# A change to a kernel

A Trainium2 kernel in raw Bass. Each change is traced through the code before it is run; then its result is given, and at the end why.

## The inputs

From the reference program:

~~~python
D_MODEL = 1024
BATCH = 1
SEQ = 1024
DEPTH = 2
HEAD_DIM = 64
GRID_W = 64
RMS_EPS = 1e-6
NEG = -1e30
A_HEADS = 8
B_HEADS = 8
DILATED_BRANCHES = ((128, 1), (512, 4), (2048, 16))
WIN_BLOCK = 128
NA_ROWS = 8
NA_COLS = 16
C_HEADS = 16
Q_LORA = 384
KV_LORA = 128
QK_NOPE = 64
QK_ROPE = 32
V_DIM = 64
ROPE_THETA = 10000.0
Q_BLOCK = 128
T5_BUCKETS = 32
T5_MAX_DIST = 1024
T5_HEADS = max(A_HEADS, C_HEADS)
D_FF = -(-8 * D_MODEL // (3 * 256)) * 256
N_EVEN = (DEPTH + 1) // 2
N_ODD = DEPTH // 2
kernel_name = "hybrid_dilated_natten_mla_encoder"
_drawn_inputs = setup_inputs
def setup_inputs(seed: int = 0) -> dict:
    key = jax.random.key(seed)
    ks = jax.random.split(key, 20)
    f32 = jnp.float32
    def w(k, shape, fan_in):
        return jax.random.normal(k, shape, f32) * (fan_in ** -0.5)
    def gain(k, shape):
        return 1.0 + 0.01 * jax.random.normal(k, shape, f32)
    mix_a_b = (A_HEADS + B_HEADS) * HEAD_DIM
    return {
        "x": jax.random.normal(ks[0], (BATCH, SEQ, D_MODEL), f32),
        "t5_table": 0.1 * jax.random.normal(ks[1], (T5_BUCKETS, T5_HEADS), f32),
        "attn_norm": gain(ks[2], (DEPTH, D_MODEL)),
        "ffn_norm": gain(ks[3], (DEPTH, D_MODEL)),
        "even_w_in": w(ks[4], (N_EVEN, D_MODEL, 3 * mix_a_b), D_MODEL),
        "na_rpb": 0.1 * jax.random.normal(ks[5], (N_EVEN, B_HEADS, 2 * NA_ROWS - 1, 2 * NA_COLS - 1), f32),
        "even_w_out": w(ks[6], (N_EVEN, mix_a_b, D_MODEL), mix_a_b),
        "odd_w_in": w(ks[7], (N_ODD, D_MODEL, Q_LORA + KV_LORA + QK_ROPE), D_MODEL),
        "mla_q_norm": gain(ks[8], (N_ODD, Q_LORA)),
        "mla_w_uq": w(ks[9], (N_ODD, Q_LORA, C_HEADS * (QK_NOPE + QK_ROPE)), Q_LORA),
        "mla_kv_norm": gain(ks[10], (N_ODD, KV_LORA)),
        "mla_w_uk": w(ks[11], (N_ODD, KV_LORA, C_HEADS * QK_NOPE), KV_LORA),
        "mla_w_uv": w(ks[12], (N_ODD, KV_LORA, C_HEADS * V_DIM), KV_LORA),
        "odd_w_out": w(ks[13], (N_ODD, C_HEADS * V_DIM, D_MODEL), C_HEADS * V_DIM),
        "ffn_w_gate": w(ks[14], (DEPTH, D_MODEL, D_FF), D_MODEL),
        "ffn_w_up": w(ks[15], (DEPTH, D_MODEL, D_FF), D_MODEL),
        "ffn_w_down": w(ks[16], (DEPTH, D_FF, D_MODEL), D_FF),
        "final_norm": gain(ks[17], (D_MODEL,)),
    }
def setup_inputs(seed=0):
    import zlib
    import numpy as np
    out = dict(_drawn_inputs(seed))
    spreads = {}
    factors = {'t5_table': 4.676,
     'attn_norm': 8.0,
     'ffn_norm': 5.646,
     'na_rpb': 4.706,
     'mla_q_norm': 8.0,
     'mla_kv_norm': 8.0,
     'final_norm': 5.748}
    for name, (base, spread) in spreads.items():
        noise = np.random.default_rng([zlib.crc32(name.encode()), seed]).standard_normal(out[name].shape)
        drawn = base * np.exp(spread * noise) if base else spread * noise
        out[name] = __import__('jax').numpy.asarray(drawn.astype(out[name].dtype))
    for name, factor in factors.items():
        out[name] = (out[name] * factor).astype(out[name].dtype)
    return out
~~~

## The kernel

This version passes the check below. Parts that the changes do not touch are left out, as marked.

~~~python
from contextlib import ExitStack
import concourse.bass as bass
from concourse import mybir
F32 = mybir.dt.float32
F32R = mybir.dt.float32r
ALU = mybir.AluOpType
ACT = mybir.ActivationFunctionType
P = 128
SEQ = 1024
DM = 1024
KT = DM // P
HALF = SEQ // 2
QB = SEQ // P
HD = 64
# ... lines 15 to 18 left out
QT, KVT, ROPE = 3, 1, 32
UQ = HD + ROPE
C_SCALE = float(UQ) ** -0.5
EPS = 1e-6
GRID = 64
NROW = 14
PADW = 128
BIG = 3.0e38
TW = SEQ + SEQ - P
REL = 2 * SEQ
NSTEP = 2 * QB
# ... lines 30 to 32 left out
TB_A = NSB * SEQ
TB_B = NSB * BW
OFF_B = TB_B + 2 * 2 * NROW * GRID
MASK_B = OFF_B + NROW * GRID
SIN = TB_A + 2 * TW
# ... lines 38 to 86 left out
def at(phase, sem, n, it=0, per=0):
    unit = 16 if sem in DMAS else 1
    v = (BASE[phase].get(sem, 0) + n) * unit
    return v if per == 0 else it * (per * unit) + v
def flipped(ap):
    return ap.rearrange("p (b c) -> p b c", c=P)[:, :, ::-1]
def blocks(ap):
    return ap.rearrange("p (b c) -> p b c", c=P)
def build(nc, x, t5, gains, w_even, rpb, w_even_out, w_odd, w_uq, w_uk, w_uv, w_odd_out, w_gate, w_up,
          w_down, eye, flip, onehot, cos, sin, mask_b, out):
    ctx = ExitStack()
    with ctx:
        def sb(name, shape, dt):
            return ctx.enter_context(nc.sbuf_tensor(name, shape, dt))
        xT = sb("xT", [P, KT * SEQ], F32)
        stage = sb("stage", [P, 2, KT * P], F32)
        row = sb("row", [P, SEQ], F32)
        rstd = sb("rstd", [P, SEQ], F32)
        hT = sb("hT", [P, 2, KT, SEQ], F32R)
        W = sb("W", [P, 3, 2, KT * P], F32R)
# ... lines 107 to 119 left out
        x3 = xT[:, :].rearrange("p (j t) -> p j t", j=KT)
# ... lines 121 to 123 left out
        def score(t, w):
            return xT[:, t % NSB * w:(t % NSB + 1) * w]
        psS = [ctx.enter_context(nc.psum_tensor(f"psS{b}", [P, SEQ], F32)) for b in range(2)]
        psD = [ctx.enter_context(nc.psum_tensor(f"psD{b}", [P, HALF], F32)) for b in range(4)]
# ... lines 128 to 131 left out
        offs = nc.dram_tensor("offs", (8 * 15, PADW), F32, kind="Internal").ap()
        names = sorted({k for _, d in PHASES for k in d}
                       | {"const", "setup", "passed", "xl0", "xl1", "xl2", "xl3", "scr", "toh"})
        S = {k: ctx.enter_context(nc.semaphore("s_" + k)) for k in names}
# ... lines 136 to 138 left out
        def whalf(w, s, k, c=P, n=P, off=0):
            return W[:, w, s, off + k * c:off + k * c + n]
        def latent_ops(e):
            q = [qk[:, 4 * e, :], qk[:, 4 * e + 1, :]]
            return q + ([qk[:, 2, :], qk[:, 3, :]] if e == 0 else [hT[:, 0, 4, :], hT[:, 1, 4, :]])
        block = ctx.enter_context(nc.Block())
        @block.sync
        def _(sp):
            sp.dma_start(xT[0:33, ONEHOT:ONEHOT + REL], onehot[:, :]).then_inc(S["toh"], 16)
# ... lines 148 to 153 left out
            sp.dma_start(xT[0:32, T5E:T5E + 16], t5[:, :]).then_inc(S["toh"], 16)
            sp.dma_start(xT[0:120, PADT + 48:PADT + 79], rpb[:, :]).then_inc(S["toh"], 16)
            sp.wait_ge(S["toh"], 48)
            sp.dma_start(offs[:, :], xT[0:120, PADT:PADT + PADW]).then_inc(S["scr"], 16)
            sp.wait_ge(S["tc"], at("load", "tc", 6))
            sp.dma_start(rel_a[:, :], xT[0:8, VREL:VREL + REL]).then_inc(S["scr"], 16)
            sp.dma_start(rel_c[:, :], xT[32:48, VREL:VREL + REL]).then_inc(S["scr"], 16)
# ... lines 161 to 164 left out
            def load(ph, n, src, it=0, per=0):
                sp.wait_ge(S["ws"], at(ph, "ws", n - 1, it, per))
                plain(sp)
                k, c = src.shape[1], src.shape[2]
                sp.dma_start(stage[:, n % 2, 0:k * c].rearrange("p (k c) -> p k c", k=k), src)\
                    .then_inc(S[f"st{n % 2}"], 16)
            def even_pair(ph, it, p, col):
                for c, first in enumerate((8 * HD, 0, 16 * HD)):
                    w = w_even[:, bass.ds(it * (2 * P) + (col + p * P + first), P)]
                    load(ph, 3 * p + c, w.rearrange("(k p) c -> p k c", p=P), it, 6)
            def rel_table(rel, e, head):
                plain(sp)
                src = bass.AP(tensor=rel.tensor, offset=head * REL, ap=[[1, P], [1, TW]])
                sp.dma_start(xT[:, TB_A + e * TW:TB_A + (e + 1) * TW], src).then_inc(S[f"tb{e}"], 16)
            sp.wait_ge(S["scr"], 48)
            sp.wait_ge(S["pk"], at("load", "pk", 1))
            sp.wait_ge(S["nl"], at("norm_a0", "nl", 16))
            with sp.Fori(0, 2, 1) as it:
                for p in range(2):
                    even_pair("attn_a", it, p, 0)
# ... lines 185 to 195 stand in the diff
                        for d in range(2):
                            src = bass.AP(tensor=offs.tensor,
                                          offset=it * (4 * 15 * PADW) + ((2 * p + e) * 15 + d) * PADW,
                                          ap=[[1, GRID], [PADW, NROW], [1, GRID]])
                            dst = xT[d * GRID:(d + 1) * GRID, OFF_B:OFF_B + NROW * GRID]
                            sp.dma_start(dst.rearrange("p (r c) -> p r c", c=GRID), src)\
                                .then_inc(S["of"], 16)
            def proj_weights(ph, w):
                sp.wait_ge(S["ws"], at(ph, "ws", 0))
                if ph == "proj_1":
                    sp.wait_ge(S["rp"], at(ph, "rp", 0))
                with sp.Fori(0, 4, 1) as it:
                    for n in range(2):
                        src = w[:, bass.ds(it * (2 * P) + n * P, P)]
                        load(ph, n, src.rearrange("(k p) c -> p k c", p=P), it, 2)
            def ffn_weights(ph, layer):
                with sp.Fori(0, NFF, 1) as it:
                    n = 0
                    for f in range(2):
                        for w in (w_gate, w_up):
                            src = w[layer, :, bass.ds(it * (2 * P) + f * P, P)]
                            load(ph, n, src.rearrange("(k p) c -> p k c", p=P), it, 6)
                            n += 1
                    for f in range(2):
                        src = w_down[layer, bass.ds(it * (2 * P) + f * P, P), :]
# ... lines 221 to 227 left out
            sp.wait_ge(S["pk"], at("norm_a1", "pk", 1))
            sp.wait_ge(S["nl"], at("norm_a1", "nl", 16))
            sp.wait_ge(S["ws"], at("attn_c", "ws", -1))
            sp.dma_start(cos_t, cos[:, :]).then_inc(S["cs"], 16)
            sp.dma_start(xT[:, SIN:SIN + SEQ], sin[:, :]).then_inc(S["cs"], 16)
            sp.wait_ge(S["kr_lo"], at("latent", "kr_lo", 2))
            uq = w_uq.rearrange("(k p) (h c) -> k p h c", p=P, c=UQ)
            with sp.Fori(0, NC_PAIRS, 1) as it:
                sp.wait_ge(S["ws"], at("attn_c", "ws", 0, it, 1))
                plain(sp)
                for k in range(QT):
                    sp.dma_start(stage[:, 0, k * P:(k + 1) * P].rearrange("p (h c) -> p h c", h=2),
                                 uq[k, :, bass.ds(it * 2, 2), 0:HD]).then_inc(S["st0"], 16)
                    o = QT * P + k * 2 * ROPE
                    sp.dma_start(stage[:, 0, o:o + 2 * ROPE].rearrange("p (h c) -> p h c", h=2),
                                 uq[k, :, bass.ds(it * 2, 2), HD:UQ]).then_inc(S["st0"], 16)
# ... lines 244 to 247 left out
                for e in range(2):
                    sp.wait_ge(S["red"], at("attn_c", "red", 8 * e - 8, it, 16))
# ... lines 250 to 258 left out
        def _(pool):
            for k, v in PRIME.items():
                pool.sem_inc(S[k], v * (16 if k in DMAS else 1))
            pool.memset(xT[0:33, T5E:T5E + 16], 1.0).then_inc(S["setup"], 1)
            pool.memset(xT[0:120, PADT:PADT + PADW], 0.0).then_inc(S["setup"], 1)
            pool.memset(ones[:, :], 1.0).then_inc(S["setup"], 1)
            pool.memset(eps[:, :], EPS).then_inc(S["setup"], 1)
            def split(ph, n, w, free, it=0, per=0, cols=KT * P, dmas=1, buf=None):
# ... lines 267 to 273 left out
                src, hi, lo = stage[:, b, 0:cols], W[:, w, 0, 0:cols], W[:, w, 1, 0:cols]
                plain(pool)
                pool.tensor_copy(hi, src).then_inc(S["whi"], 1)
                pool.wait_ge(S["whi"], at(ph, "whi", n + 1, it, per))
                pool.tensor_tensor(lo, src, hi.bitcast(F32), ALU.subtract).then_inc(S["ws"], 1)
# ... lines 279 to 286 left out
            def ffn_weights(ph):
                slots = [(0, ("sc", 0, 8)), (1, ("dn", 0, 16)), (2, ("dn", 0, 16)),
                         (0, ("sc", 2, 8)), (1, ("sc", 4, 8)), (2, ("sc", 6, 8))]
                with pool.Fori(0, NFF, 1) as it:
                    for n, (w, free) in enumerate(slots):
                        split(ph, n, w, free, it, 6)
            even_weights("attn_a")
            even_weights("attn_b")
            pool.wait_ge(S["sc"], at("proj_0", "sc", 19 - 3 - NSTEP))
# ... lines 296 to 298 left out
            pool.wait_ge(S["dn"], at("latent", "dn", 0))
            for n in range(5):
                split("latent", n, n % 3, ("sc", n - 2, 0) if n >= 3 else None,
                      cols=KT * P if n < 4 else KT * ROPE)
            pool.wait_ge(S["sc"], at("attn_c", "sc", 0))
            with pool.Fori(0, NC_PAIRS, 1) as it:
                split("attn_c", 0, 0, ("sc", 4 - 20, 20), it, 1, cols=QT * (P + 2 * ROPE) + 2 * P, dmas=8, buf=0)
            pool.wait_ge(S["sc"], at("proj_1", "sc", 4 - 20))
            proj_weights("proj_1")
            pool.wait_ge(S["sc"], at("ffn_1", "sc", 0))
# ... lines 309 to 317 stand in the diff
                return mm
            def h_of(s, k, h):
                return hT[:, s, k, h * HALF:(h + 1) * HALF]
            def mean_square(ph, tiles):
                u = 0
                for j0 in tiles:
                    for h in range(2):
                        for j in range(j0):
                            pe.wait_ge(S["sq"], at(ph, "sq", u + 1))
                            pe.matmul(psD[h][:, :], ones[:, :], row[:, (u % 2) * HALF:(u % 2 + 1) * HALF],
# ... lines 328 to 332 left out
            for c in range(4):
                mm = pe.matmul(psS[c // 2][0:8, (c % 2) * HALF:(c % 2 + 1) * HALF],
                               xT[0:33, T5E:T5E + 8], xT[0:33, ONEHOT + c * HALF:ONEHOT + (c + 1) * HALF],
                               start=True, stop=True)
            mm.then_inc(S["tv"], 1)
            for c in range(4):
                mm = pe.matmul(psD[c][0:16, :], xT[0:32, T5E:T5E + 16],
                               xT[0:32, ONEHOT + c * HALF:ONEHOT + (c + 1) * HALF], start=True, stop=True)
            mm.then_inc(S["tv"], 1)
            pe.wait_ge(S["const"], 48)
            pe.wait_ge(S["tc"], at("load", "tc", 2))
            for t in range(QB):
                pe.wait_ge(S[f"xl{t % 4}"], 16 * (t // 4 + 1))
                if t >= 2:
                    pe.wait_ge(S["xc"], at("load", "xc", t - 1))
                for j in range(KT):
                    mm = pe.transpose(psS[t % 2][:, j * P:(j + 1) * P], xin[t % 4][:, j * P:(j + 1) * P],
                                      eye_t[:, :])
                mm.then_inc(S["xt"], 1)
# ... lines 352 to 374 stand in the diff
                        pe.wait_ge(S["nm"], at(ph, "nm", u + 1, it, 16))
                        cut = (nt + 1) // 2
                        for b, (j0, j1) in enumerate(((0, cut), (cut, nt))):
                            pe.wait_ge(S["lo"], at(ph, "lo", 2 + 2 * u + b - 1, it, 34))
                            for j in range(j0, j1):
                                mm = pe.transpose(psD[b][:, (j - j0) * P:(j - j0 + 1) * P],
                                                  score(u, wide)[:, j * P:(j + 1) * P], flip_t[:, :])
                            mm.then_inc(S["tp"], 1)
                    if t >= 4 and t % 2 == 0 or t == NSTEP + 2:
                        g = (t - 4) // 2
                        if g < QB:
                            e = g // 4
                            k0, nk, _ = window((2 * g) % QB)
                            pe.wait_ge(S["lo"], at(ph, "lo", 2 + 4 * g + 4, it, 34))
                            pe.wait_ge(S["oa"], at(ph, "oa", g - 1, it, 8))
                            n = 0
                            for j in range(nk // P):
                                for s in range(2):
                                    mm = pe.matmul(psD[2 + g % 2][:, 0:256], vv[:, k0 // P + j, e, :],
                                                   PT[:, g % 2, s, j, :], start=n == 0,
                                                   stop=n == 2 * nk // P - 1)
                                    n += 1
                            mm.then_inc(S["pv"], 1)
            def turn_v(ph, it):
                pe.wait_ge(S["vt"], at(ph, "vt", 1, it, 1))
                for b in range(2):
                    pe.wait_ge(S["lo"], at(ph, "lo", b - 1, it, 34))
                    for j in range(4):
                        o = (4 * b + j) * P
                        mm = pe.transpose(psD[b][:, j * P:(j + 1) * P], row[:, o:o + P], eye_t[:, :])
                    mm.then_inc(S["tp"], 1)
            def even_operands(e, i):
                q = qk[:, 3 * e, i * P:(i + 1) * P]
                return [(q, qk[:, 3 * e + 1, :]), (q, qk[:, 3 * e + 2, :])]
            def even_phase(ph, norm, window, wide):
                with pe.Fori(0, 4, 1) as it:
                    for c, (ps, wait) in enumerate(((0, ("red", 0, 16)), (1, ("red", 0, 16)),
                                                    (0, ("kq_lo", 4, 6)))):
# ... lines 413 to 421 stand in the diff
                              {0: [("kq_lo", 6, 6)], 1: [("vt", 1, 1)]}, 1)
            even_phase("attn_a", "norm_a0", a_window, SEQ)
            even_phase("attn_b", None, b_window, BW)
            def proj(ph):
                pe.wait_ge(S["nl"], at(ph, "nl", 8))
                with pe.Fori(0, 4, 1) as it:
                    for n in range(2):
                        pe.wait_ge(S["ws"], at(ph, "ws", n + 1, it, 2))
                        pe.wait_ge(S["xa"], at(ph, "xa", n - 1, it, 2))
                        for h in range(2):
                            mm = product(psS[n], h, range(KT), lambda s, k, n=n: whalf(n, s, k), h_of)
                        mm.then_inc(S["sc"], 1)
            def ffn(ph, norm):
                with pe.Fori(0, NFF, 1) as it:
                    for f in range(2):
                        for g in range(2):
# ... lines 438 to 448 stand in the diff
                        pe.wait_ge(S["al"], at(ph, "al", 3 + h, it, 4))
                        for m in range(KT):
                            n = h * KT + m
                            pe.wait_ge(S["xa"], at(ph, "xa", n - 3, it, 16))
                            o = psD[n % 4][:, :]
                            for f in range(2):
                                c = h * HALF
                                pe.matmul(o, whalf(1 + f, 0, m), act[:, f, 0, c:c + HALF],
                                          start=f == 0, stop=False)
                                pe.matmul(o, whalf(1 + f, 0, m), act[:, f, 1, c:c + HALF],
                                          start=False, stop=False)
                                mm = pe.matmul(o, whalf(1 + f, 1, m), act[:, f, 0, c:c + HALF],
                                               start=False, stop=f == 1)
                            mm.then_inc(S["dn"], 1)
            proj("proj_0")
            pe.wait_ge(S["xa"], at("norm_f0", "xa", 0))
            mean_square("norm_f0", [KT])
            ffn("ffn_0", "norm_f0")
            pe.wait_ge(S["xa"], at("norm_a1", "xa", 0))
            mean_square("norm_a1", [KT])
            for c in range(5):
                pe.wait_ge(S["ws"], at("latent", "ws", c + 1))
# ... lines 471 to 480 stand in the diff
                qh, ql, kh, kl = latent_ops(e)
                b = slice(i * P, (i + 1) * P)
                return [(qh[0:UQ, b], kh[0:UQ, :]), (qh[0:UQ, b], kl[0:UQ, :]), (ql[0:UQ, b], kh[0:UQ, :])]
            pe.wait_ge(S["nl"], at("latent", "nl", 8))
            pe.wait_ge(S["kr_lo"], at("latent", "kr_lo", 2))
            o_r, o_k, o_v = QT * P, QT * (P + 2 * ROPE), QT * (P + 2 * ROPE) + P
            with pe.Fori(0, NC_PAIRS, 1) as it:
                ph = "attn_c"
# ... lines 489 to 506 stand in the diff
            ffn("ffn_1", "norm_f1")
            pe.wait_ge(S["xa"], at("last", "xa", 0))
            mean_square("last", [KT])
            for t in range(QB):
                if t % 4 == 0:
                    pe.wait_ge(S["nt"], at("last", "nt", 8 * (t // 4 + 1)))
                if t >= 2:
                    pe.wait_ge(S["yc"], at("last", "yc", t - 1))
                for j in range(KT):
                    mm = pe.transpose(psS[t % 2][:, j * P:(j + 1) * P], x3[:, j, t * P:(t + 1) * P],
                                      eye_t[:, :])
                mm.then_inc(S["yt"], 1)
        @block.scalar
        def _(sc):
            def square(ph, u, src):
                sc.wait_ge(S["sqm"], at(ph, "sqm", u - 1))
                sc.activation(row[:, (u % 2) * HALF:(u % 2 + 1) * HALF], src, ACT.Square)\
                    .then_inc(S["sq"], 1)
            def root(ph, n, u, h, width):
                sc.wait_ge(S["sqm"], at(ph, "sqm", u))
                sc.activation(rstd[:, h * HALF:(h + 1) * HALF], psD[h][:, :], ACT.Sqrt,
                              bias=eps[:, 0:1], scale=1.0 / width).then_inc(S["sr"], 1)
            def keep_hi(ph, u, j, h):
                sc.wait_ge(S["nt"], at(ph, "nt", u + 1))
                sc.activation(hT[:, 0, j, h * HALF:(h + 1) * HALF], psD[2 + u % 2][:, :], ACT.Copy)\
                    .then_inc(S["nh"], 1)
            def norm(ph, keep=True):
# ... lines 534 to 546 left out
            sc.dma_start(park[:, :], xT[:, :]).then_inc(S["pk"], 16)
            norm("norm_a0")
            def attention(ph, it, window, wide, pair0):
                for t in range(NSTEP + 5):
                    if 2 <= t < NSTEP + 2:
# ... lines 552 to 555 left out
                        for b, (j0, j1) in enumerate(((0, cut), (cut, nt))):
# ... lines 557 to 559 left out
                            sc.activation(PT[:, g % 2, 0, j0:j1, q:q + P],
                                          blocks(psD[b][:, 0:(j1 - j0) * P]), ACT.Copy).then_inc(S["hi"], 1)
                    if t < NSTEP:
                        nk = window(t % QB)[1]
                        sc.wait_ge(S["red"], at(ph, "red", t + 1, it, 16))
# ... lines 565 to 578 left out
            def store_head(ph, it, g, pair0):
                e, c = g // 4, (g % 4) * 256
                sc.wait_ge(S["oa"], at(ph, "oa", g + 1, it, 8))
                sc.dma_start(heads[bass.ds(it * P + (pair0 * P + e * HD), HD), c:c + 256],
                             o_out[:, g % 2, :]).then_inc(S[f"od{g % 2}"], 16)
            def keep_v(ph, it):
                for b in range(2):
                    sc.wait_ge(S["tp"], at(ph, "tp", b + 1, it, 34))
                    sc.activation(vv[:, 4 * b:4 * b + 4, :, 0:HD],
                                  psD[b][:, :].rearrange("p (k e d) -> p k e d", k=4, e=2), ACT.Copy)\
                        .then_inc(S["hi"], 1)
            def even_phase(ph, window, wide, pair0):
                with sc.Fori(0, 4, 1) as it:
                    sc.wait_ge(S["sc"], at(ph, "sc", 1, it, 19))
                    for e in range(2):
                        for d in range(2):
                            sc.activation(qk[d * HD:(d + 1) * HD, 3 * e + 1, :],
                                          psS[0][e * HD:(e + 1) * HD, :], ACT.Copy).then_inc(S["kq_hi"], 1)
                    sc.wait_ge(S["sc"], at(ph, "sc", 2, it, 19))
                    for e in range(2):
                        sc.activation(flipped(qk[0:HD, 3 * e, :]), blocks(psS[1][e * HD:(e + 1) * HD, :]),
                                      ACT.Copy, scale=HD ** -0.5).then_inc(S["kq_hi"], 1)
                    sc.wait_ge(S["sc"], at(ph, "sc", 3, it, 19))
                    sc.activation(row[:, :], psS[0][:, :], ACT.Copy).then_inc(S["vt"], 1)
# ... lines 603 to 608 stand in the diff
                    sc.wait_ge(S[f"od{b}"], at(ph, f"od{b}", 0))
                sc.wait_ge(S["lo"], at(ph, "lo", 0))
                h3 = heads.rearrange("(j p) t -> p j t", p=P)
                for b in range(2):
                    sc.dma_start(x3[:, 4 * b:4 * b + 4, :], h3[:, 4 * b:4 * b + 4, :])\
                        .then_inc(S[f"ol{b}"], 16)
                for j in range(KT):
                    if j % 4 == 0:
                        sc.wait_ge(S[f"ol{j // 4}"], at(ph, f"ol{j // 4}", 1))
                    sc.activation(hT[:, 0, j, :], x3[:, j, :], ACT.Copy).then_inc(S["nh"], 1)
                for b in range(2):
                    sc.wait_ge(S["nl"], at(ph, "nl", 4 * b + 4))
                    sc.dma_start(x3[:, 4 * b:4 * b + 4, :],
                                 park[:, 4 * b * SEQ:(4 * b + 4) * SEQ].rearrange("p (j t) -> p j t", j=4))\
                        .then_inc(S[f"xr{b}"], 16)
            def ffn(ph):
                with sc.Fori(0, NFF, 1) as it:
                    for f in range(2):
                        for h in range(2):
                            c = slice(h * HALF, (h + 1) * HALF)
                            sc.wait_ge(S["sc"], at(ph, "sc", 4 * f + h + 1, it, 8))
                            sc.wait_ge(S["al"], at(ph, "al", 2 * f + h - 1, it, 4))
                            sc.activation(row[:, c], psS[0][:, c], ACT.Silu).then_inc(S["sl"], 1)
                        for h in range(2):
                            c = slice(h * HALF, (h + 1) * HALF)
                            sc.wait_ge(S["pr"], at(ph, "pr", 2 * f + h + 1, it, 4))
                            sc.activation(act[:, f, 0, c], row[:, c], ACT.Copy).then_inc(S["ah"], 1)
# ... lines 636 to 639 left out
            sc.wait_ge(S["xa"], at("norm_a1", "xa", 0))
            sc.dma_start(park[:, :], xT[:, :]).then_inc(S["pk"], 16)
            norm("norm_a1")
            sc.wait_ge(S["pk"], at("norm_a1", "pk", 1))
            sc.wait_ge(S["nl"], at("norm_a1", "nl", 16))
            for c in range(5):
                sc.wait_ge(S["sc"], at("latent", "sc", c + 1))
                sc.activation(x3[:, c, :], psS[c % 2][:, :], ACT.Copy).then_inc(S["raw"], 1)
            sc.wait_ge(S["raw"], at("latent", "raw", 5))
            u = n = 0
            for j0, nj in ((0, QT), (QT, KVT)):
                for h in range(2):
                    for j in range(nj):
                        square("latent", u, x3[:, j0 + j, h * HALF:(h + 1) * HALF])
                        u += 1
                    if n >= 2:
                        sc.wait_ge(S["nt"], at("latent", "nt", QT * (n - 1)))
                    root("latent", n, u, h, nj * P)
                    n += 1
                if j0 == 0:
                    for v in range(2 * QT):
                        keep_hi("latent", v, v % QT, v // QT)
            for v in range(2):
                keep_hi("latent", 2 * QT + v, QT, v)
            sc.wait_ge(S["rp"], at("latent", "rp", 4))
            for e in range(2):
                sc.activation(latent_ops(e)[2][HD:UQ, :], psS[1][0:ROPE, :], ACT.Copy)\
                    .then_inc(S["kr_hi"], 1)
# ... lines 668 to 691 stand in the diff
            norm("norm_f1")
            ffn("ffn_1")
            sc.wait_ge(S["xa"], at("last", "xa", 0))
            norm("last", keep=False)
        @block.vector
        def _(ve):
            ve.wait_ge(S["tv"], 1)
            for b in range(2):
                ve.tensor_copy(xT[0:8, VREL + b * SEQ:VREL + (b + 1) * SEQ], psS[b][0:8, :])\
                    .then_inc(S["tc"], 1)
            ve.wait_ge(S["tv"], 2)
            for c in range(4):
                ve.tensor_copy(xT[32:48, VREL + c * HALF:VREL + (c + 1) * HALF], psD[c][0:16, :])\
                    .then_inc(S["tc"], 1)
            ve.wait_ge(S["scr"], 48)
            for t in range(QB):
                ve.wait_ge(S["xt"], t + 1)
                ve.tensor_copy(x3[:, :, t * P:(t + 1) * P], blocks(psS[t % 2][:, :])).then_inc(S["xc"], 1)
            def reciprocal(ph, n, h):
                ve.wait_ge(S["sr"], at(ph, "sr", n + 1))
                r = rstd[:, h * HALF:(h + 1) * HALF]
                ve.reciprocal(r, r).then_inc(S["rr"], 1)
                ve.wait_ge(S["rr"], at(ph, "rr", n + 1))
            def scaled(ph, u, h, src, g):
                ve.scalar_tensor_tensor(psD[2 + u % 2][:, :], src[:, h * HALF:(h + 1) * HALF],
                                        gain[:, g:g + 1], rstd[:, h * HALF:(h + 1) * HALF],
                                        ALU.mult, ALU.mult).then_inc(S["nt"], 1)
            def keep_lo(ph, u, j, h):
                c = slice(h * HALF, (h + 1) * HALF)
                ve.wait_ge(S["nh"], at(ph, "nh", u + 1))
                ve.tensor_tensor(hT[:, 1, j, c], psD[2 + u % 2][:, :], hT[:, 0, j, c].bitcast(F32),
                                 ALU.subtract).then_inc(S["nl"], 1)
            def units(ph, n, u0, h, tiles, g):
                reciprocal(ph, n, h)
                for j in range(len(tiles) + 1):
                    if j < len(tiles):
                        if u0 + j >= 2:
                            ve.wait_ge(S["nl"], at(ph, "nl", u0 + j - 1))
# ... lines 730 to 732 left out
            def norm(ph, g):
# ... lines 734 to 738 left out
            def attention(ph, it, nsc, nfix, window, wide, bank0, table, ready, build):
                for t in range(NSTEP + 5):
                    if t < NSTEP:
                        e, i = t // QB, t % QB
                        _, nk, off = window(i)
# ... lines 744 to 749 left out
                        ve.tensor_tensor_reduce(score(t, wide)[:, 0:nk], psS[(t + bank0) % 2][:, 0:nk],
                                                table(e)[:, off:off + nk], -1.0, BIG, ALU.add, ALU.min,
                                                mneg[:, t % 2:t % 2 + 1]).then_inc(S["red"], 1)
                    if 2 <= t < NSTEP + 2:
# ... lines 754 to 757 left out
                        for b, (j0, j1) in enumerate(((0, cut), (cut, nt))):
                            ve.wait_ge(S["hi"], at(ph, "hi", 2 + 2 * u + b + 1, it, 34))
                            ve.tensor_tensor(PT[:, g % 2, 1, j0:j1, q:q + P],
                                             blocks(psD[b][:, 0:(j1 - j0) * P]),
                                             PT[:, g % 2, 0, j0:j1, q:q + P].bitcast(F32),
                                             ALU.subtract).then_inc(S["lo"], 1)
                    if 1 <= t <= NSTEP:
                        u = t - 1
                        nk = window(u % QB)[1]
# ... lines 767 to 771 left out
                        ve.tensor_scalar(s, s, r, None, ALU.mult).then_inc(S["nm"], 1)
                    if t == 3 and build:
                        build(1, it)
                    if t >= 5 and t % 2 == 1:
                        g = (t - 5) // 2
                        if g < QB:
                            ve.wait_ge(S["oc"], at(ph, "oc", g + 1, it, 8))
                            ve.wait_ge(S[f"od{g % 2}"], at(ph, f"od{g % 2}", g // 2, it, 4))
                            ve.tensor_tensor(o_out[:, g % 2, :], psD[2 + g % 2][0:HD, 0:256],
                                             o_lo[:, g % 2, :], ALU.add).then_inc(S["oa"], 1)
            def keep_v(ph, it):
                for b in range(2):
                    ve.wait_ge(S["hi"], at(ph, "hi", b + 1, it, 34))
                    v = vv[:, 4 * b:4 * b + 4, :, :]
                    ve.tensor_tensor(v[:, :, :, HD:P], psD[b][:, :].rearrange("p (k e d) -> p k e d", k=4, e=2),
                                     v[:, :, :, 0:HD].bitcast(F32), ALU.subtract).then_inc(S["lo"], 1)
            def even_phase(ph, window, wide, table, ready, build):
                with ve.Fori(0, 4, 1) as it:
                    if build:
                        build(0, it)
                    for e in range(2):
                        kh = qk[:, 3 * e + 1, :].bitcast(F32)
                        for d in range(2):
                            ve.wait_ge(S["kq_hi"], at(ph, "kq_hi", 2 * e + 2, it, 6))
                            ve.tensor_tensor(qk[d * HD:(d + 1) * HD, 3 * e + 2, :],
                                             psS[0][e * HD:(e + 1) * HD, :], kh[0:HD, :],
                                             ALU.subtract).then_inc(S["kq_lo"], 1)
                    for e in range(2):
                        ve.wait_ge(S["kq_hi"], at(ph, "kq_hi", 5 + e, it, 6))
                        ve.scalar_tensor_tensor(flipped(qk[HD:P, 3 * e, :]),
                                                blocks(psS[1][e * HD:(e + 1) * HD, :]), HD ** -0.5,
                                                flipped(qk[0:HD, 3 * e, :]).bitcast(F32),
                                                ALU.mult, ALU.subtract).then_inc(S["kq_lo"], 1)
# ... lines 805 to 810 left out
            def build_b(e, it):
                if e == 0:
                    ve.wait_ge(S["bm"], at("attn_b", "bm", 1))
                ve.wait_ge(S["of"], at("attn_b", "of", 2 * e + 2, it, 4))
                rows = "p (r c) -> p r c"
                off = xT[:, OFF_B:OFF_B + NROW * GRID]
                col = xT[:, MASK_B:MASK_B + GRID].unsqueeze(1).broadcast_to([P, NROW, GRID])
                ve.tensor_tensor(off_table(e)[:, 0:NROW * GRID].rearrange(rows, c=GRID),
                                 off.rearrange(rows, c=GRID), col, ALU.add).then_inc(S["bb"], 1)
# ... lines 820 to 824 left out
            even_phase("attn_b", b_window, BW, off_table,
                       lambda e, it: ve.wait_ge(S["bb"], at("attn_b", "bb", 2 * e + 2, it, 4)), build_b)
            def proj(ph):
                for j in range(KT):
                    ve.wait_ge(S["nh"], at(ph, "nh", j + 1))
                    ve.tensor_tensor(hT[:, 1, j, :], x3[:, j, :], hT[:, 0, j, :].bitcast(F32),
                                     ALU.subtract).then_inc(S["nl"], 1)
                for b in range(2):
                    ve.wait_ge(S[f"xr{b}"], at(ph, f"xr{b}", 1))
                with ve.Fori(0, 4, 1) as it:
                    for n in range(2):
                        ve.wait_ge(S["sc"], at(ph, "sc", n + 1, it, 2))
                        xm = xT[:, bass.ds(it * (2 * SEQ) + n * SEQ, SEQ)]
                        ve.tensor_tensor(xm, psS[n][:, :], xm, ALU.add).then_inc(S["xa"], 1)
            def ffn(ph):
                with ve.Fori(0, NFF, 1) as it:
                    for f in range(2):
                        for h in range(2):
                            c = slice(h * HALF, (h + 1) * HALF)
# ... lines 844 to 846 left out
                            ve.tensor_tensor(row[:, c], psS[1][:, c], row[:, c], ALU.mult)\
                                .then_inc(S["pr"], 1)
                            ve.wait_ge(S["ah"], at(ph, "ah", n, it, 4))
                            ve.tensor_tensor(act[:, f, 1, c], row[:, c], act[:, f, 0, c].bitcast(F32),
                                             ALU.subtract).then_inc(S["al"], 1)
                    for h in range(2):
                        for m in range(KT):
                            n = h * KT + m
                            ve.wait_ge(S["dn"], at(ph, "dn", n + 1, it, 16))
                            xm = x3[:, m, h * HALF:(h + 1) * HALF]
                            ve.tensor_tensor(xm, psD[n % 4][:, :], xm, ALU.add).then_inc(S["xa"], 1)
                    ve.wait_ge(S["xa"], at(ph, "xa", 16, it, 16))
            proj("proj_0")
            ve.wait_ge(S["xa"], at("norm_f0", "xa", 0))
            norm("norm_f0", 16)
            ffn("ffn_0")
            norm("norm_a1", 8)
            units("latent", 0, 0, 0, [(x3[:, j, :], j) for j in range(QT)], 40)
            units("latent", 1, QT, 1, [(x3[:, j, :], j) for j in range(QT)], 40)
# ... lines 866 to 883 stand in the diff
                ve.tensor_tensor(kl[HD:UQ, :], psS[1][0:ROPE, :], kh[HD:UQ, :].bitcast(F32), ALU.subtract)\
# ... lines 885 to 910 stand in the diff
            ve.wait_ge(S["xa"], at("norm_f1", "xa", 0))
            norm("norm_f1", 24)
            ffn("ffn_1")
            for h in range(2):
                reciprocal("last", h, h)
                for j in range(KT):
                    xm = x3[:, j, h * HALF:(h + 1) * HALF]
                    ve.scalar_tensor_tensor(xm, xm, gain[:, 32 + j:33 + j], rstd[:, h * HALF:(h + 1) * HALF],
                                            ALU.mult, ALU.mult).then_inc(S["nt"], 1)
            for t in range(QB):
# ... lines 921 to 925 left out
                ve.tensor_copy(stage[:, t % 2, :], psS[t % 2][:, :]).then_inc(S["yc"], 1)
def shape_tables(np):
    eye = np.eye(P, dtype=np.float32)
    rel = np.arange(REL) - (SEQ - 1)
# ... lines 930 to 978 left out
~~~

## The check

Each version is built for the chip and then run in the instruction-level simulator with its race detector on. The run must end, and the outputs must be finite and agree with the reference within bounds. A version can fail by a data race, a semaphore race, a deadlock, NaN or inf, wrong values, a read of memory that it has not written, or a refusal by the build. The simulator fills memory that was never written with NaN and refuses most reads of bytes that still belong to an earlier tile. The race detector takes semaphore waits and drains, with what follows from them, as order. Queue order serves between TensorE's matmuls and transposes, except in the row-tile case below; on another engine it does not order a compute instruction's write after an earlier compute instruction's read, whatever the distance. It also counts as data races, when nothing orders them, two engines on one PSUM bank and 32-partition quadrant, reads included; two matmuls from different row tiles of one tiling mode into one bank and quadrant; and two Pool instructions in which different Q7 cores both read or both write the same 16 partitions, the cores being counted from each operand's start partition. A wait on an engine's compute instruction covers its earlier compute instructions. Most reads of SBUF or PSUM bytes last written under another tensor's name are refused, padding included.

## Change 1, to the kernel above

~~~diff
--- before.py
+++ after.py
@@ -185,11 +185,10 @@
                     for e in range(2):
                         sp.wait_ge(S["red"], at("attn_a", "red", 16 * p + 8 * e - 8, it, 32))
                         rel_table(rel_a, e, it * 4 + (2 * p + e))
-            sp.wait_ge(S["lo"], at("attn_b", "lo", 0))
-            sp.dma_start(xT[:, MASK_B:MASK_B + (NROW + 1) * GRID], mask_b[:, :]).then_inc(S["bm"], 16)
             with sp.Fori(0, 2, 1) as it:
                 for p in range(2):
                     even_pair("attn_b", it, p, A_COLS)
+                    sp.wait_ge(S["lo"], at("attn_b", "lo", 0))
                     for e in range(2):
                         sp.wait_ge(S["bb"], at("attn_b", "bb", 4 * p + 2 * e, it, 8))
                         plain(sp)
@@ -309,9 +308,11 @@
             ffn_weights("ffn_1")
         @block.tensor
         def _(pe):
-            def product(ps, h, ks, wop, rhs):
+            def product(ps, h, ks, wop, rhs, norm=None):
                 o = ps[:, h * HALF:(h + 1) * HALF]
                 for n, k in enumerate(ks):
+                    if norm:
+                        pe.wait_ge(S["nl"], at(norm, "nl", KT * h + k + 1))
                     pe.matmul(o, wop(0, k), rhs(0, k, h), start=n == 0, stop=False)
                     pe.matmul(o, wop(0, k), rhs(1, k, h), start=False, stop=False)
                     mm = pe.matmul(o, wop(1, k), rhs(0, k, h), start=False, stop=n == len(ks) - 1)
@@ -352,23 +353,25 @@
             pe.wait_ge(S["setup"], 4)
             mean_square("norm_a0", [KT])
             def attention(ph, it, window, wide, operands, first, bank0):
+                def scores(t):
+                    e, i = t // QB, t % QB
+                    k0, nk, _ = window(i)
+                    for sem, n, per in first.get(t, ()):
+                        pe.wait_ge(S[sem], at(ph, sem, n, it, per))
+                    if t >= 2:
+                        pe.wait_ge(S["red"], at(ph, "red", t - 1, it, 16))
+                    ops = operands(e, i)
+                    ps = psS[(t + bank0) % 2]
+                    for c in range(0, nk, HALF):
+                        w = min(HALF, nk - c)
+                        for n, (q, k) in enumerate(ops):
+                            mm = pe.matmul(ps[:, c:c + w], q, k[:, k0 + c:k0 + c + w],
+                                           start=n == 0, stop=n == len(ops) - 1)
+                    mm.then_inc(S["sc"], 1)
+                scores(0)
                 for t in range(NSTEP + 3):
-                    if t < NSTEP:
-                        e, i = t // QB, t % QB
-                        k0, nk, _ = window(i)
-                        if t in first:
-                            for sem, n, per in first[t]:
-                                pe.wait_ge(S[sem], at(ph, sem, n, it, per))
-                        if t >= 2:
-                            pe.wait_ge(S["red"], at(ph, "red", t - 1, it, 16))
-                        ops = operands(e, i)
-                        ps = psS[(t + bank0) % 2]
-                        for c in range(0, nk, HALF):
-                            w = min(HALF, nk - c)
-                            for n, (q, k) in enumerate(ops):
-                                mm = pe.matmul(ps[:, c:c + w], q, k[:, k0 + c:k0 + c + w],
-                                               start=n == 0, stop=n == len(ops) - 1)
-                        mm.then_inc(S["sc"], 1)
+                    if t + 1 < NSTEP:
+                        scores(t + 1)
                     if 2 <= t < NSTEP + 2:
                         u = t - 2
                         nt = window(u % QB)[1] // P
@@ -413,9 +416,8 @@
                         pe.wait_ge(S["ws"], at(ph, "ws", c + 1, it, 3))
                         pe.wait_ge(S[wait[0]], at(ph, wait[0], wait[1], it, wait[2]))
                         for h in range(2):
-                            if norm and c == 0:
-                                pe.wait_ge(S["nl"], at(norm, "nl", 8 * (h + 1)))
-                            mm = product(psS[ps], h, range(KT), lambda s, k, c=c: whalf(c, s, k), h_of)
+                            mm = product(psS[ps], h, range(KT), lambda s, k, c=c: whalf(c, s, k), h_of,
+                                         norm if c == 0 else None)
                         mm.then_inc(S["sc"], 1)
                     turn_v(ph, it)
                     attention(ph, it, window, wide, even_operands,
@@ -438,11 +440,10 @@
                             n = 2 * f + g
                             pe.wait_ge(S["ws"], at(ph, "ws", n + 1, it, 6))
                             for h in range(2):
-                                if n == 0:
-                                    pe.wait_ge(S["nl"], at(norm, "nl", 8 * (h + 1)))
                                 sem = "pr" if g else "sl"
                                 pe.wait_ge(S[sem], at(ph, sem, 2 * f + h - 1, it, 4))
-                                product(psS[g], h, range(KT), lambda s, k, w=n % 3: whalf(w, s, k), h_of)\
+                                product(psS[g], h, range(KT), lambda s, k, w=n % 3: whalf(w, s, k), h_of,
+                                        norm if n == 0 else None)\
                                     .then_inc(S["sc"], 1)
                     pe.wait_ge(S["ws"], at(ph, "ws", 6, it, 6))
                     for h in range(2):
@@ -471,10 +472,9 @@
                 if c >= 2:
                     pe.wait_ge(S["raw"], at("latent", "raw", c - 1))
                 for h in range(2):
-                    if c == 0:
-                        pe.wait_ge(S["nl"], at("norm_a1", "nl", 8 * (h + 1)))
                     mm = product(psS[c % 2], h, range(KT),
-                                 lambda s, k, c=c: whalf(c % 3, s, k, P if c < 4 else ROPE), h_of)
+                                 lambda s, k, c=c: whalf(c % 3, s, k, P if c < 4 else ROPE), h_of,
+                                 "norm_a1" if c == 0 else None)
                 mm.then_inc(S["sc"], 1)
             mean_square("latent", [QT, KVT])
             def latent_pair_ops(e, i):
@@ -489,18 +489,19 @@
                 pe.wait_ge(S["ws"], at(ph, "ws", 1, it, 1))
                 pe.wait_ge(S["red"], at(ph, "red", 0, it, 16))
                 for ks, ps, wop, wait in (
-                        ((3,), 0, lambda s, k: whalf(0, s, 0, off=o_k), None),
-                        (range(QT), 1, lambda s, k: whalf(0, s, k), None),
-                        ((3,), 0, lambda s, k: whalf(0, s, 0, off=o_v), ("kq_lo", 2, 6)),
-                        (range(QT), 1, lambda s, k: whalf(0, s, k, 2 * ROPE, off=o_r), ("kq_lo", 4, 6))):
+                        (range(QT), 1, lambda s, k: whalf(0, s, k, 2 * ROPE, off=o_r), None),
+                        ((3,), 0, lambda s, k: whalf(0, s, 0, off=o_v), None),
+                        ((3,), 0, lambda s, k: whalf(0, s, 0, off=o_k), ("vt", 1, 1)),
+                        (range(QT), 1, lambda s, k: whalf(0, s, k), ("kq_lo", 2, 6))):
+                    if len(ks) == QT and wait:
+                        turn_v(ph, it)
                     if wait:
                         pe.wait_ge(S[wait[0]], at(ph, wait[0], wait[1], it, wait[2]))
                     for h in range(2):
                         mm = product(psS[ps], h, ks, wop, h_of)
                     mm.then_inc(S["sc"], 1)
-                turn_v(ph, it)
                 attention(ph, it, a_window, SEQ, latent_pair_ops,
-                          {0: [("vt", 1, 1), ("kq_lo", 6, 6)]}, 0)
+                          {0: [("kq_lo", 5, 6)], 1: [("kq_lo", 6, 6)]}, 0)
             proj("proj_1")
             pe.wait_ge(S["xa"], at("norm_f1", "xa", 0))
             mean_square("norm_f1", [KT])
@@ -603,6 +604,8 @@
                     keep_v(ph, it)
                     attention(ph, it, window, wide, pair0)
             even_phase("attn_a", a_window, SEQ, 0)
+            sc.wait_ge(S["lo"], at("attn_b", "lo", 0))
+            sc.dma_start(xT[:, MASK_B:MASK_B + (NROW + 1) * GRID], mask_b[:, :]).then_inc(S["bm"], 16)
             even_phase("attn_b", b_window, BW, 4)
             def gather_heads(ph):
                 for b in range(2):
@@ -668,24 +671,24 @@
             with sc.Fori(0, NC_PAIRS, 1) as it:
                 ph = "attn_c"
                 sc.wait_ge(S["sc"], at(ph, "sc", 1, it, 20))
-                for e in range(2):
-                    sc.activation(latent_ops(e)[2][0:HD, :], psS[0][e * HD:(e + 1) * HD, :], ACT.Copy)\
-                        .then_inc(S["kq_hi"], 1)
-                sc.wait_ge(S["sc"], at(ph, "sc", 2, it, 20))
-                for e in range(2):
-                    sc.activation(flipped(latent_ops(e)[0][0:HD, :]), blocks(psS[1][e * HD:(e + 1) * HD, :]),
-                                  ACT.Copy, scale=C_SCALE).then_inc(S["kq_hi"], 1)
-                sc.wait_ge(S["sc"], at(ph, "sc", 3, it, 20))
-                sc.activation(row[:, :], psS[0][:, :], ACT.Copy).then_inc(S["vt"], 1)
-                sc.wait_ge(S["sc"], at(ph, "sc", 4, it, 20))
                 sc.activation(rstd[0:HD, :], psS[1][0:HD, :], ACT.Copy, scale=C_SCALE)\
                     .then_inc(S["ra"], 1)
+                sc.wait_ge(S["sc"], at(ph, "sc", 2, it, 20))
+                sc.activation(row[:, :], psS[0][:, :], ACT.Copy).then_inc(S["vt"], 1)
                 keep_v(ph, it)
                 sc.wait_ge(S["rp"], at(ph, "rp", 4, it, 4))
                 for e in range(2):
                     sc.activation(flipped(latent_ops(e)[0][HD:UQ, :]),
                                   blocks(psS[1][e * ROPE:(e + 1) * ROPE, :]), ACT.Copy)\
                         .then_inc(S["kq_hi"], 1)
+                sc.wait_ge(S["sc"], at(ph, "sc", 3, it, 20))
+                for e in range(2):
+                    sc.activation(latent_ops(e)[2][0:HD, :], psS[0][e * HD:(e + 1) * HD, :], ACT.Copy)\
+                        .then_inc(S["kq_hi"], 1)
+                sc.wait_ge(S["sc"], at(ph, "sc", 4, it, 20))
+                for e in range(2):
+                    sc.activation(flipped(latent_ops(e)[0][0:HD, :]), blocks(psS[1][e * HD:(e + 1) * HD, :]),
+                                  ACT.Copy, scale=C_SCALE).then_inc(S["kq_hi"], 1)
                 attention(ph, it, a_window, SEQ, 0)
             gather_heads("proj_1")
             sc.wait_ge(S["xa"], at("norm_f1", "xa", 0))
@@ -866,18 +869,18 @@
             units("latent", 2, 2 * QT, 0, [(x3[:, QT, :], QT)], 43)
             units("latent", 3, 2 * QT + 1, 1, [(x3[:, QT, :], QT)], 43)
             swap = [(i + ROPE // 2) % ROPE for i in range(ROPE)]
-            def rotate(ph, it, per, src, n):
+            def rotate(ph, it, per, src, n, temp):
                 plain(ve)
-                ve.stream_shuffle(row[0:n, :], src, swap).then_inc(S["rp"], 1)
+                ve.stream_shuffle(temp[0:n, :], src, swap).then_inc(S["rp"], 1)
                 ve.tensor_tensor(psS[1][0:n, :], src, cos_t[0:n, :], ALU.mult).then_inc(S["rp"], 1)
                 ve.wait_ge(S["rp"], at(ph, "rp", 2, it, per))
-                ve.tensor_tensor(row[0:n, :], row[0:n, :], xT[0:n, SIN:SIN + SEQ], ALU.mult)\
+                ve.tensor_tensor(temp[0:n, :], temp[0:n, :], xT[0:n, SIN:SIN + SEQ], ALU.mult)\
                     .then_inc(S["rp"], 1)
                 ve.wait_ge(S["rp"], at(ph, "rp", 3, it, per))
-                ve.tensor_tensor(psS[1][0:n, :], psS[1][0:n, :], row[0:n, :], ALU.add).then_inc(S["rp"], 1)
+                ve.tensor_tensor(psS[1][0:n, :], psS[1][0:n, :], temp[0:n, :], ALU.add).then_inc(S["rp"], 1)
             ve.wait_ge(S["cs"], at("latent", "cs", 2))
             ve.wait_ge(S["raw"], at("latent", "raw", 5))
-            rotate("latent", 0, 0, x3[0:ROPE, 4, :], ROPE)
+            rotate("latent", 0, 0, x3[0:ROPE, 4, :], ROPE, row)
             for e in range(2):
                 ve.wait_ge(S["kr_hi"], at("latent", "kr_hi", 2))
                 kh, kl = latent_ops(e)[2:]
@@ -885,26 +888,26 @@
                     .then_inc(S["kr_lo"], 1)
             with ve.Fori(0, NC_PAIRS, 1) as it:
                 ph = "attn_c"
+                ve.wait_ge(S["ra"], at(ph, "ra", 1, it, 1))
+                rotate(ph, it, 4, rstd[0:HD, :], HD, score(0, SEQ))
                 for e in range(2):
                     ve.wait_ge(S["kq_hi"], at(ph, "kq_hi", 1 + e, it, 6))
+                    qh, ql = latent_ops(e)[:2]
+                    ve.tensor_tensor(flipped(ql[HD:UQ, :]), blocks(psS[1][e * ROPE:(e + 1) * ROPE, :]),
+                                     flipped(qh[HD:UQ, :]).bitcast(F32), ALU.subtract)\
+                        .then_inc(S["kq_lo"], 1)
+                keep_v(ph, it)
+                for e in range(2):
+                    ve.wait_ge(S["kq_hi"], at(ph, "kq_hi", 3 + e, it, 6))
                     kh, kl = latent_ops(e)[2:]
                     ve.tensor_tensor(kl[0:HD, :], psS[0][e * HD:(e + 1) * HD, :], kh[0:HD, :].bitcast(F32),
                                      ALU.subtract).then_inc(S["kq_lo"], 1)
                 for e in range(2):
-                    ve.wait_ge(S["kq_hi"], at(ph, "kq_hi", 3 + e, it, 6))
+                    ve.wait_ge(S["kq_hi"], at(ph, "kq_hi", 5 + e, it, 6))
                     qh, ql = latent_ops(e)[:2]
                     ve.scalar_tensor_tensor(flipped(ql[0:HD, :]), blocks(psS[1][e * HD:(e + 1) * HD, :]),
                                             C_SCALE, flipped(qh[0:HD, :]).bitcast(F32),
                                             ALU.mult, ALU.subtract).then_inc(S["kq_lo"], 1)
-                keep_v(ph, it)
-                ve.wait_ge(S["ra"], at(ph, "ra", 1, it, 1))
-                rotate(ph, it, 4, rstd[0:HD, :], HD)
-                for e in range(2):
-                    ve.wait_ge(S["kq_hi"], at(ph, "kq_hi", 5 + e, it, 6))
-                    qh, ql = latent_ops(e)[:2]
-                    ve.tensor_tensor(flipped(ql[HD:UQ, :]), blocks(psS[1][e * ROPE:(e + 1) * ROPE, :]),
-                                     flipped(qh[HD:UQ, :]).bitcast(F32), ALU.subtract)\
-                        .then_inc(S["kq_lo"], 1)
                 attention(ph, it, 20, 4, a_window, SEQ, 0, rel_table,
                           lambda e, it: ve.wait_ge(S[f"tb{e}"], at("attn_c", f"tb{e}", 1, it, 1)), None)
             proj("proj_1")
~~~

### Trace

1. The diff, in order.
 - SP and ACT: the mask DMA into `xT[MASK_B...]` (`bm`) moves from SP to ACT. The SP wait on `lo` moves behind `even_pair("attn_b")`.
 - PE `product`: an optional per-k wait on `nl`, used by even c=0, ffn n=0 and latent c=0, replaces one wait per half.
 - PE `attention`: scores are issued one step ahead (`psS`, `sc`, `red`).
 - Latent pair on PE, ACT and VE: product order becomes rope-q, V, K, q. `kq_hi`/`kq_lo` are renumbered, `turn_v` moves, and the keys of `first` change.
 - `rotate` takes `temp`: `row` before the loop, `score(0, SEQ)` inside it.

2. Mask DMA. Do attn_a accesses of those xT bytes finish first? ACT has `wait_ge(S["lo"], at("attn_b","lo",0))`, the value SP used. The last `lo` follows `hi`, which follows `tp`, so the last PE reads of the scores are covered. VE's table reads and its `tb` waits come earlier on VE. The reader `build_b` waits `bm` 1. ACT blocks only after its own attn_a attention, and VE's remaining `lo` needs only `hi` already issued. This is closed.

3. SP prefetch. Attn_b loads may now land while attn_a runs. Load 0 waits `ws` at base-1. Attn_a makes 4*3=12 splits, so 11 are done, including split 10, the last user of stage 0. Load 1 waits base+0, which is split 11 on stage 1. Load 2 waits base+1. The pool's slot waits are in lines left out; the printed `split` form takes a `free` sc count, and nothing printed shows it depending on SP's old delay. The `offs` DMAs still come after the `lo` wait. Repeating that wait in the loop is harmless because the count only grows. SP's three loads for p=0 need W slots freed by products of the preceding pair, not by the `of` data behind them, so there is no cycle.

4. Per-k waits. `at(norm, "nl", KT*h + k + 1)`: h=0,k=0 waits 1; h=0,k=7 waits 8; h=1,k=0 waits 9; h=1,k=7 waits 16. `keep_lo` increments once per (h, j) unit and waits `nh` u+1 first, so count 8h+k+1 covers both the high and low tile of that k and half. Is psS[0] touched during the norm? `scaled` uses psD[2..3], and `mean_square` uses psD[0..1] and is earlier on PE. In norm_a0 VE's `xc` copies of psS precede its `nl`. In norm_f0 and norm_f1 the `xa` wait covers the proj reads. In norm_a1 `xa` follows `al`, hence `pr` and `sl`. The final matmul of each half still needs 8 or 16, so `sc` fires no earlier relative to the norm. Later iterations meet the same constants at once. No fault here.

5. Score lookahead, bank safety. `scores(t)` waits `red` t-1, which means score t-2, the last holder of that psS tensor, has been consumed. At t=2 this is `red` 1; at t=9 it is 8; at t=15 it is 14. The order of `sc` is unchanged: scores 0..15 after the products, 16 in all, since `t + 1 < NSTEP` ends at 15.

6. Lookahead, deadlock. PE trip t issues scores(t+1) before transposing u=t-2. It needs VE's red(t-1). VE's trip t-2 before that does lo(u=t-4), whose `tp` came in PE trip t-2, and nm(u=t-3), fed by ACT from an earlier red. An `oa` in VE trip t-2 has g=(t-7)/2, whose `pv` was PE trip 2g+4=t-3. For t=9, oa 1 needs PE trip 6. The slot-reuse wait in VE is left out, but red(t-1) could need at most transposes of u=t-1-NSB. With NSB of 2 that is u=t-3, transposed in PE trip t-1, already behind. No cycle forms.

7. Even `first`: t=0 uses psS[1] and waits `kq_lo` 6; t=1 uses psS[0] holding V and waits `vt` 1. Both waits survive in `scores`. This one closes quickly.

8. Latent products. PE waits `red` 0 of the pair, and before the loop `kr_lo` 2, so both psS are free. Rope-q goes to psS[1] (sc 1), V to psS[0] (sc 2). K to psS[0] waits `vt` 1, ACT's only read of V. The fourth entry has `len(ks)` 3 and a wait, so `turn_v` runs first. Then `kq_lo` 2 guards psS[1], and q is sc 4. Pool's free count of 4-20 still names the last weight read.

9. Latent ACT and VE handshake. ACT: sc 1, `ra`; sc 2, `vt`; `keep_v` waits `tp`. PE reaches `turn_v` after K, which needs only `vt`, and its `lo` waits name the previous pair (b-1 = -1, 0). Then ACT waits `rp` 4, gives kq_hi 1,2; sc 3 gives 3,4; sc 4 gives 5,6. VE: `ra`, rotate (rp 4), kq_lo 1,2, `keep_v` on hi 1,2, then kq_lo 3,4 and 5,6. Each wait names something earlier, so the order resolves.

10. PSUM pairs here. kq_lo 1 reads psS[1] rows 0-31 while kq_hi 2 may read rows 32-63: different quadrants. K and q halves are rows 0-63 and 64-127, again disjoint. PE writing V or K into psS[0] beside VE on psS[1] uses other banks. The Trainium skill's PSUM page makes bank and quadrant the unit, so these are clean.

11. `first` for latent: t=0 writes psS[0] after `kq_lo` 5. VE's kl reads (3,4) are earlier, and ACT's K reads precede kq_hi 5, which VE awaited. The e=0 operands are complete: rope low 1, kl 3, q low 5. t=1 writes psS[1] after `kq_lo` 6, so both q halves have been read by both engines. e=1 operands first matter at t=8.

12. `temp = score(0, SEQ)`, xT columns 0-1023, partitions 0-63. Is old data there still read? At it≥1, `ra` follows sc 1, issued after all transposes of the previous pair on PE, which themselves waited `nm`; ACT's exp reads precede `nm`. At it=0 it holds raw latent tile 0: ACT's squares reach VE through `sqm` and `sr`, and VE's own `scaled` reads return through `nt` and `nh`. SIN and the tables start at TB_A or above. Could red(0) overwrite temp while VE's last rotate op reads it? VE waits kq_hi 1, and ACT issued that after `rp` 4. The shuffle's operands start at partition 0, fp32, SBUF.

13. `row`: ACT writes it after sc 2. The previous `turn_v` reads are earlier on PE, and the pre-loop rotate is covered by `kr_lo`. `rstd` is rewritten after sc 1, behind the previous rotate through `red`. Rope writes to qh and ql come after the previous scores through sc 1; vv writes come after `tp`, behind the previous `pv`.

14. Weighing: no fault is found. The riskiest new access is the rotate scratch in score slot 0, closed by `ra` behind sc 1 on one side and by kq_hi behind `rp` 4 on the other. The unseen pool slot waits leave a small remainder. The forecast is a pass.

Verdict before the run: it passes the check (chance of passing: 88 in 100).

### Result

The version passed the check.

## Why change 1 passed

A near version deadlocked:

~~~text
DeadlockException: Deadlock detected!
simulate(): machine quiescent with 42 timeline(s) still parked — deadlock:
  core 0 I-3486: parked on SemWait { wait: SyncWait { sync_type: semaphore, id: 110, ant_name: Some("s_kq_lo"), wait_mode: sem_ge_reg, wait_value: None, wait_reg: Some("PE_tmp_3483") }, receive_overhead_ns: 29 }
  core 0 I-3503: parked
~~~

From that version to this one:

~~~diff
--- before.py
+++ after.py
@@ -494,4 +494,6 @@
                         ((3,), 0, lambda s, k: whalf(0, s, 0, off=o_k), ("vt", 1, 1)),
                         (range(QT), 1, lambda s, k: whalf(0, s, k), ("kq_lo", 2, 6))):
+                    if len(ks) == QT and wait:
+                        turn_v(ph, it)
                     if wait:
                         pe.wait_ge(S[wait[0]], at(ph, wait[0], wait[1], it, wait[2]))
@@ -499,5 +501,4 @@
                         mm = product(psS[ps], h, ks, wop, h_of)
                     mm.then_inc(S["sc"], 1)
-                turn_v(ph, it)
                 attention(ph, it, a_window, SEQ, latent_pair_ops,
                           {0: [("kq_lo", 5, 6)], 1: [("kq_lo", 6, 6)]}, 0)
~~~

The easiest place to break was the latent pair's V turn. ACT now runs `keep_v(ph, it)` before it issues `kq_hi` 1 and 2. That `keep_v` waits for the pair's `tp` 1 and 2, which only PE's `turn_v` raises. VE gives `kq_lo` 1 and 2 only after `kq_hi` 1 and 2, and PE's fourth product waits on `("kq_lo", 2, 6)`. So `turn_v` must be issued ahead of that wait. The line `if len(ks) == QT and wait:` picks exactly the fourth entry and puts `turn_v(ph, it)` there, after K. Its own needs, `vt` 1 and earlier `lo` counts, depend on nothing later.

The near version had `turn_v` after the product loop. The ring was PE on `kq_lo`, VE on `kq_hi` 1, ACT on `tp`, PE's `turn_v` behind its own wait. The message names a PE register wait on `s_kq_lo`; likely this one, since it does not print the value. The old kernel also had `turn_v` last, but ACT's K and q copies, and VE's `kq_lo` 1 to 4, came before `keep_v`, so PE's waits for 2 and 4 could be met.

The deciding rule comes from the code: each engine's block issues in order, and a wait must name an increment that does not sit behind it.

On a chip. No chip run of this version is shown, and a pass in the simulator leaves that open.

The trace in hindsight. The forecast was right. Step 9 decided it: it ran the ACT and VE orders and found that PE "reaches `turn_v` after K, which needs only `vt`", which is the point where the near version hung. Step 8 had placed `turn_v` ahead of the `kq_lo` 2 wait. Step 3 rested on the left-out slot waits of `split`, and step 6 took NSB as 2 without a printed value; the run shows no hang or race there. Step 14 ranked the rotate scratch as riskiest; the near run shows the `turn_v` position to be just as sensitive.

To carry over. When products and their copies are reordered across engines, follow each wait of the new order through every engine back to its increment, and check that no step of the chain, such as a transpose between two products, is issued behind that same wait.
